# A change to a kernel

A Trainium2 kernel in Tile for eight cores. Each change is traced through the code before it is run; then its result is given, and at the end why.

## The inputs

From the reference program:

~~~python
D_MODEL = 1024
BATCH = 1
SEQ = 2048
DEPTH = 1
HEAD_DIM = 64
N_ATTN_HEADS = 8
N_KV_HEADS = 2
N_GMLP_GROUPS = 8
GMLP_GROUP_DIM = 64
ATTN_WIDTH = N_ATTN_HEADS * HEAD_DIM
KV_WIDTH = N_KV_HEADS * HEAD_DIM
GMLP_WIDTH = N_GMLP_GROUPS * GMLP_GROUP_DIM
MIX_WIDTH = ATTN_WIDTH + GMLP_WIDTH
IN_WIDTH = ATTN_WIDTH + 2 * KV_WIDTH + 2 * GMLP_WIDTH
WINDOW = 128
BLOCK = 128
CHUNK = 128
N_BUCKETS = 32
MAX_DISTANCE = 128
D_FF = -(-8 * D_MODEL // (3 * 256)) * 256
ALPHA = (2 * DEPTH) ** 0.25
BETA = (8 * DEPTH) ** -0.25
LN_EPS = 1e-5
NEG_INF = -1e30
kernel_name = "hymba_gmlp_swa_sink_deepnorm_adaln"
_first_inputs = setup_float32
_narrow_inputs = setup_float32
~~~

The reference program's inputs, by name, type and shape, before any split over the cores:

~~~text
x: bfloat16 [1, 2048, 1024]
c: bfloat16 [1, 1024]
rel_bias: bfloat16 [32, 8]
w_ada: bfloat16 [1, 1024, 6144]
b_ada: bfloat16 [1, 6144]
w_in: bfloat16 [1, 1024, 1792]
b_in: bfloat16 [1, 1792]
attn_sinks: bfloat16 [1, 8]
gmlp_ln_g: bfloat16 [1, 512]
gmlp_ln_b: bfloat16 [1, 512]
gmlp_w_s: bfloat16 [1, 8, 128, 128]
gmlp_b_s: bfloat16 [1, 8, 128]
attn_out_g: bfloat16 [1, 512]
gmlp_out_g: bfloat16 [1, 512]
w_out: bfloat16 [1, 1024, 1024]
ln1_g: bfloat16 [1, 1024]
ln1_b: bfloat16 [1, 1024]
w_gate_up: bfloat16 [1, 1024, 5632]
w_down: bfloat16 [1, 2816, 1024]
ln2_g: bfloat16 [1, 1024]
ln2_b: bfloat16 [1, 1024]
~~~

## The kernel

This version passes the check below.

~~~python
import math
import numpy as np
import ml_dtypes
import concourse.bass as bass
import concourse.tile as tile
from concourse import mybir
from concourse.libnrt import ArmIdentity
from concourse.replica_groups import get_dma_mask_from_physical
BF = mybir.dt.bfloat16
F32 = mybir.dt.float32
ALU = mybir.AluOpType
ACT = mybir.ActivationFunctionType
AX = mybir.AxisListType
D = 1024
KC = 8
FF = 2816
NF = 22
ALPHA = 2.0 ** 0.25
EPS = 1e-5
NEG = -1e30
GROUPS = [list(range(8))]
LOGICAL = {a.logical: a for a in (ArmIdentity(k, n=128) for k in range(128))}
CORES = ("core_a", "core_b", "hbm")
def input_shard_spec():
    return {"c": (None, CORES), "w_ada": (None, CORES, None)}
def _bucket(n):
    n = np.maximum(np.asarray(n), 0)
    nf = np.maximum(n, 16).astype(np.float32)
    large = 16 + (np.log(nf / np.float32(16)) / math.log(8.0) * 16).astype(np.int32)
    large = np.minimum(large, 31)
    return np.where(n < 16, n, large)
def _consts():
    bf = ml_dtypes.bfloat16
    sq = np.zeros((128, 256), np.float32)
    sq[:, 0:128] = np.eye(128)
    sq[:, 128:256] = np.triu(np.ones((128, 128)))
    small = np.zeros((40, 384 + 512 + 4 + 512), np.float32)
    for k in range(384):
        d = k - 127
        small[_bucket(d) if 0 <= d < 128 else 32, k] = 1.0
    for g in range(8):
        small[g, 384 + g * 64 : 384 + (g + 1) * 64] = 1.0
        small[32 + g, 384 + g * 64 : 384 + (g + 1) * 64] = 1.0
    for r in range(36):
        small[r, 896 + r % 4] = 1.0
        small[r, 900 + (r % 4) * 128 : 900 + (r % 4 + 1) * 128] = 1.0
    small[36, 898:900] = 1.0
    halo = np.zeros((8, 1), np.float32)
    halo[0, 0] = NEG
    return sq.astype(bf), small.astype(bf), halo
def kernel(tc, ins, outs):
    nc = tc.nc
    out = outs[0]
    sq_np, small_np, halo_np = _consts()
    sq_d = nc.inline_tensor(sq_np, name="csq")
    small_d = nc.inline_tensor(small_np, name="csmall")
    halo_d = nc.inline_tensor(halo_np, name="chalo")
    def row(name, lo=0, n=None):
        a = ins[name][0:1, :]
        return a if n is None else a[:, lo : lo + n]
    def dap(name, off, ap):
        return bass.AP(ins[name], off, ap)
    SYNC = mybir.DependencyInfo(mybir.DependencyClass.Sync, mybir.DependencyReason.DATA)
    def after(inst, gate):
        tc.add_manual_dep(inst.ins, gate.ins.name, SYNC, reason="load order")
        return inst
    bulk = []
    def load(dst, src, gate=None, depth=3):
        d = nc.sync.dma_start(out=dst, in_=src)
        if gate is not None:
            after(d, gate)
        elif len(bulk) >= depth:
            after(d, bulk[-depth])
        bulk.append(d)
        return d
    with (
        tc.tile_pool(name="pers", bufs=1) as pp,
        tc.tile_pool(name="wg", bufs=8) as pwg,
        tc.tile_pool(name="wo", bufs=1) as pwo,
        tc.tile_pool(name="zz", bufs=2) as pz,
        tc.tile_pool(name="sm", bufs=2) as psm,
        tc.tile_pool(name="ps", bufs=8, space=bass.MemoryType.PSUM) as pps,
        tc.tile_pool(name="dr", bufs=1, space=bass.MemoryType.DRAM) as pdr,
        tc.manual_schedule(),
    ):
        def bank(dt=F32, n=None, name="bank"):
            return pps.tile([128, n or (512 if dt == F32 else 1024)], dt, name=name, tag="bank")
        early = tc.tile_pool(name="early", bufs=1)
        pe_ = early.__enter__()
        cT = pp.tile([128, 1], BF, name="cT")
        nc.sync.dma_start(out=cT[:], in_=dap("c", 0, [[1, 128], [1, 1]]))
        wadaA = pwg.tile([128, 2048], BF, name="wadaA", tag="wgu")
        nc.scalar.dma_start(out=wadaA[:], in_=ins["w_ada"][0, :, 0:2048])
        brow = pp.tile([33, 1024], BF, name="brow")
        nc.scalar.dma_start(out=brow[0:33:32, :], in_=dap("b_in", 768, [[0, 2], [1, 1024]]))
        sq = pp.tile([128, 256], BF, name="sq")
        nc.scalar.dma_start(out=sq[:], in_=sq_d[:, :])
        ident = sq[:, 0:128]
        triu = sq[:, 128:256]
        small = pp.tile([40, 1412], BF, name="small")
        sc = pp.tile([128, 1], BF, name="sc")
        nc.scalar.activation(sc[:], cT[:], ACT.Silu)
        pid = nc.sync.partition_id()
        own = pid * 256
        x = pp.tile([128, 2, 1024], BF, name="x")
        nc.sync.dma_start(out=x[:], in_=ins["x"][0, bass.ds(own, 256), :].rearrange("(b p) d -> p b d", p=128))
        nc.sync.dma_start(out=small[:], in_=small_d[:, :])
        recvA = pp.tile([37, 512], BF, name="recvA")
        nc.vector.memset(recvA[32:37, :], 1.0)
        recvB = [pp.tile([36, 512], BF, name=f"recvB{i}") for i in range(2)]
        nc.sync.dma_start(out=recvA[32:36, :], in_=dap("b_ada", 0, [[512, 4], [1, 512]]))
        ws = pwg.tile([128, 8, 128], BF, name="ws", tag="wgu")
        rel = pp.tile([33, 8], BF, name="rel")
        ones = pp.tile([33, 128], BF, name="ones")
        scr = pp.tile([128, 32], BF, name="scr")
        mhalf = pp.tile([128, 8], F32, name="mhalf")
        nc.vector.memset(mhalf[:], -0.5)
        warm_act = pp.tile([128, 8], BF, name="warm_act")
        nc.vector.memset(rel[32:33, :], NEG)
        nc.vector.memset(ones[:], 1.0)
        nc.sync.dma_start(out=rel[0:32, :], in_=ins["rel_bias"][:, :])
        bq = pp.tile([128, 6], BF, name="bq")
        nc.vector.tensor_copy(scr[:], sc[:].to_broadcast([128, 32]))
        def ada_mm(src):
            p = bank(name="ada")
            for j in range(4):
                nc.tensor.matmul(p[32 * j : 32 * j + 32, :], scr[:], src[:, 512 * j : 512 * j + 512],
                                 start=True, stop=True, tile_position=(0, 32 * j))
            return p
        modA = pe_.tile([128, 512], BF, name="modA")
        pA = [bank(name="ada") for _ in range(2)]
        for h in range(2):
            for j in range(4):
                nc.tensor.matmul(pA[h][32 * j : 32 * j + 32, 0:256], scr[:], wadaA[:, 512 * j + 256 * h : 512 * j + 256 * h + 256],
                                 start=True, stop=True, tile_position=(0, 32 * j))
        nc.vector.tensor_copy(modA[:, 0:256], pA[0][:, 0:256])
        gateA = nc.scalar.activation(modA[:, 256:512], pA[1][:, 0:256], ACT.Copy)
        with tc.collective(replica_groups=GROUPS, shared_outs=[recvA[0:32, :]], sems=1) as cc:
            (s0,) = cc.sems
            inc = cc.remote_dma_broadcast_einops(recvA[0:32, :], modA[0:128:32, :], remote_sem=s0,
                                                 repeat="R j f -> S (R j) f")
            cc.wait_inc(s0, inc, acquire=[recvA[0:32, :]])
        kvT = pe_.tile([128, 3, 256], BF, name="kvT")
        collB = tc.collective(replica_groups=GROUPS, shared_outs=[recvB[0][0:32], recvB[1][0:32], kvT[:, 0]], sems=3)
        ccB = collB.__enter__()
        winv = ins["w_in"][0].rearrange("(k p) n -> p k n", p=128)
        win = pe_.tile([128, KC, 1792], BF, name="win")
        wadaB = pwg.tile([128, 2, 2048], BF, name="wadaB", tag="wgu")
        wadaBv = ins["w_ada"][0, :, 2048:6144].rearrange("p (s n) -> p s n", s=2)
        wo = pwo.tile([128, KC, 1024], BF, name="wo", tag="wo")
        H0, H1 = slice(0, 4), slice(4, 8)
        load(win[:, :, 512:768], winv[:, :, 512:768], gate=gateA)
        nc.sync.dma_start(out=bq[:, 4:6], in_=dap("b_in", 512, [[1, 128], [128, 2]]))
        load(win[:, H0, 1280:1792], winv[:, H0, 1280:1792])
        load(win[:, H1, 1280:1792], winv[:, H1, 1280:1792])
        nc.sync.dma_start(out=bq[0:64, 0:4], in_=dap("b_in", 0, [[1, 64], [64, 4]]))
        nc.sync.dma_start(out=bq[64:128, 0:4], in_=dap("b_in", 256, [[1, 64], [64, 4]]))
        hT = pe_.tile([128, KC, 256], BF, name="hT")
        def x_transpose(b):
            p = bank(BF, name="xTp")
            src = x[:, b, :]
            for k in range(KC):
                nc.tensor.transpose(p[:, k * 128 : (k + 1) * 128], src[:, k * 128 : (k + 1) * 128], ident)
            return p
        def modulate(eng, dst, src, k):
            if eng is nc.scalar:
                nc.scalar.activation(dst, src, ACT.Identity, scale=mA[:, 8 + k : 9 + k], bias=mA[:, k : k + 1])
            else:
                nc.vector.tensor_scalar(dst, src, mA[:, 8 + k : 9 + k], mA[:, k : k + 1], ALU.mult, ALU.add)
        def warm(n):
            p = bank(name="warm")
            for _ in range(n):
                nc.tensor.matmul(p[:, 0:256], ident, sq[:], start=True, stop=True)
        def bias_pair(what):
            ps = [bank(name="pg") for _ in range(2)]
            for b in range(2):
                nc.tensor.matmul(ps[b][:], ones[32 * b : 32 * b + 1, :], brow[32 * b : 32 * b + 1, what * 512 : what * 512 + 512],
                                 start=True, stop=False, tile_position=(32 * b, 0))
            return ps
        pgv = bias_pair(1)
        warm(4)
        pxt = [x_transpose(b) for b in range(2)]
        pm = bank(name="pmA")
        pmv = pm[:, 0:16].rearrange("p (i j) -> p i j", i=4)
        for i in range(4):
            nc.tensor.matmul(pmv[:, i, :], recvA[:, i * 128 : (i + 1) * 128], small[0:37, 896:900], start=True, stop=True)
        mA = pp.tile([128, 16], F32, name="mA")
        pmr = pm[:, 0:16].rearrange("p (i j) -> p j i", i=4)
        mAv = mA[:].rearrange("p (j i) -> p j i", j=4)
        nc.vector.tensor_copy(mAv[:], pmr[:])
        for k in range(KC):
            ks = slice(k * 128, (k + 1) * 128)
            modulate(nc.vector, hT[:, k, 0:128], pxt[0][:, ks], k)
            if k < 6:
                modulate(nc.scalar, hT[:, k, 128:256], pxt[1][:, ks], k)
        for k in (6, 7):
            modulate(nc.vector, hT[:, k, 128:256], pxt[1][:, k * 128 : k * 128 + 128], k)
        pb = bank(name="pbias")
        nc.tensor.matmul(pb[0:8, 0:384], rel[:], small[0:33, 0:384], start=True, stop=True)
        eb = pp.tile([8, 384], BF, name="eb")
        nc.vector.tensor_copy(eb[:], pb[0:8, 0:384])
        warm(1)
        edr = pdr.tile([8, 384], BF, name="edr")
        bkf = pp.tile([128, 2], F32, name="bkf")
        load(win[:, H0, 0:512], winv[:, H0, 0:512])
        nc.sync.dma_start(out=edr[:], in_=eb[:])
        hmask = pp.tile([128, 1], F32, name="hmask")
        nc.sync.dma_start(out=hmask[:], in_=halo_d[bass.ds(pid, 1), :].to_broadcast([128, 1]))
        sink = pp.tile([128, 8], BF, name="sink")
        nc.sync.dma_start(out=sink[:], in_=dap("attn_sinks", 0, [[0, 128], [1, 8]]))
        load(win[:, H1, 0:512], winv[:, H1, 0:512])
        bias = pe_.tile([128, 8, 3, 128], BF, name="bias")
        edr_ap = edr[:]
        nc.sync.dma_start(out=bias[:, :, 0:2, :], in_=bass.AP(edr_ap.tensor, edr_ap.offset, [[1, 128], [384, 8], [1, 256]]))
        load(wadaB[:, 0, :], wadaBv[:, 0, :])
        load(win[:, H0, 768:1280], winv[:, H0, 768:1280])
        bs = pp.tile([40, 128], BF, name="bs")
        lng = pp.tile([128, 2, 512], BF, name="lng")
        og = pp.tile([128, 8], BF, name="og")
        nc.sync.dma_start(out=recvB[0][32:36, :], in_=dap("b_ada", 2048, [[512, 4], [1, 512]]))
        def late_loads(gB):
            load(win[:, H1, 768:1280], winv[:, H1, 768:1280], gate=gB)
            nc.sync.dma_start(out=lng[:, 0, :], in_=dap("gmlp_ln_g", 0, [[0, 128], [1, 512]]))
            nc.sync.dma_start(out=lng[:, 1, :], in_=dap("gmlp_ln_b", 0, [[0, 128], [1, 512]]))
            nc.sync.dma_start(out=ws[:], in_=ins["gmlp_w_s"][0].rearrange("g t s -> t g s"))
            load(wo[:, 0:2, :], wov[:, 0:2, :])
            nc.sync.dma_start(out=og[:, 0:4], in_=dap("attn_out_g", 0, [[1, 128], [128, 4]]))
            nc.sync.dma_start(out=og[:, 4:8], in_=dap("gmlp_out_g", 0, [[1, 128], [128, 4]]))
            for o in (0, 32):
                nc.sync.dma_start(out=bs[o : o + 8, :], in_=ins["gmlp_b_s"][0])
            load(wo[:, 2:4, :], wov[:, 2:4, :])
            load(wadaB[:, 1, :], wadaBv[:, 1, :])
            nc.sync.dma_start(out=recvB[1][32:36, :], in_=dap("b_ada", 4096, [[512, 4], [1, 512]]))
            load(wo[:, 4:6, :], wov[:, 4:6, :])
        def late_loads2(gB):
            load(wo[:, 6:8, :], wov[:, 6:8, :], gate=gB)
            nc.sync.dma_start(out=l1c[:, 0, :], in_=dap("ln1_g", 0, [[1, 128], [128, 8]]))
            nc.sync.dma_start(out=l1c[:, 1, :], in_=dap("ln1_b", 0, [[1, 128], [128, 8]]))
            for g in range(8):
                load_wgu(pwg, g, tag="wgu")
                if g == 3:
                    load_rows("ln1_g", "ln1_b")
        wov = ins["w_out"][0].rearrange("(k p) n -> p k n", p=128)
        l1c = pp.tile([128, 2, 8], BF, name="l1c")
        wguv = ins["w_gate_up"][0].rearrange("(k p) n -> p k n", p=128)
        wgu = []
        def load_wgu(pool, g, **kw):
            t = pool.tile([128, KC, 512], BF, name=f"wgu{g}", **kw)
            load(t[:, :, 0:256], wguv[:, :, g * 256 : (g + 1) * 256])
            load(t[:, :, 256:512], wguv[:, :, FF + g * 256 : FF + (g + 1) * 256])
            wgu.append(t)
        lnb = {}
        def load_rows(*names):
            for nm in names:
                lnb[nm] = pp.tile([128, 1024], BF, name="bc_" + nm)
                nc.sync.dma_start(out=lnb[nm][:], in_=dap(nm, 0, [[0, 128], [1, 1024]]))
        def rsqrt(dst, src, eps, scale=None):
            n = src.shape[-1]
            t = psm.tile([128, 8], F32, name="rs", tag="rs")
            if scale is None:
                nc.vector.tensor_scalar(t[:, 0:n], src, eps, None, ALU.add)
            else:
                nc.vector.tensor_scalar(t[:, 0:n], src, scale, eps, ALU.mult, ALU.add)
            nc.gpsimd.tensor_tensor(dst, t[:, 0:n], mhalf[:, 0:n], ALU.pow)
        def proj_g(b, what, p, ks=range(KC)):
            lo = 768 + what * 512
            for k in ks:
                nc.tensor.matmul(p[:], hT[:, k, b * 128 : (b + 1) * 128], win[:, k, lo : lo + 512],
                                 start=False, stop=(k == KC - 1))
            return p
        def gelu(b, what, p):
            t = pe_.tile([128, 512], BF, name=f"gel{b}{what}")
            nc.scalar.activation(t[:], p[:], ACT.Gelu_apprx_tanh)
            return t
        def g3(t):
            return t[:].rearrange("p (g c) -> p g c", g=8)
        def bc64(t):
            return t[:].unsqueeze(2).to_broadcast([128, 8, 64])
        def gmlp_center(b, gv):
            gsum = psm.tile([128, 8], F32, name="gsum", tag="gsum")
            nc.vector.tensor_reduce(gsum[:], g3(gv), AX.X, ALU.add)
            mean = psm.tile([128, 8], F32, name="mean", tag="mean")
            nc.vector.tensor_scalar(mean[:], gsum[:], 1.0 / 64, None, ALU.mult)
            vn = pe_.tile([128, 512], BF, name=f"vn{b}")
            nc.gpsimd.tensor_tensor(g3(vn), g3(gv), bc64(mean), ALU.subtract)
            sqv = pe_.tile([128, 512], BF, name=f"sqv{b}")
            nc.gpsimd.tensor_tensor(sqv[:], vn[:], vn[:], ALU.mult)
            return vn, sqv
        def gmlp_rstd(vn, sqv):
            gvar = psm.tile([128, 8], F32, name="gvar", tag="gvar")
            nc.vector.tensor_reduce(gvar[:], g3(sqv), AX.X, ALU.add)
            grs = psm.tile([128, 8], F32, name="grs", tag="grs")
            rsqrt(grs[:], gvar[:], EPS, 1.0 / 64)
            return vn, grs
        def gmlp_affine(vn, grs):
            nc.gpsimd.tensor_tensor(g3(vn), g3(vn), bc64(grs), ALU.mult)
            nc.gpsimd.tensor_tensor(vn[:], vn[:], lng[:, 0, :], ALU.mult)
            nc.gpsimd.tensor_tensor(vn[:], vn[:], lng[:, 1, :], ALU.add)
        nc.vector.tensor_copy(bkf[:], bq[:, 4:6])
        pkv = [bank(name="pkv") for _ in range(2)]
        for k in range(KC):
            for w in range(2):
                nc.tensor.matmul(pkv[w][:, 0:256], win[:, k, 512 + w * 128 : 640 + w * 128], hT[:, k, :],
                                 start=(k == 0), stop=(k == KC - 1))
        nc.vector.tensor_scalar(kvT[:, 1:3, 0:128], pkv[0][:, 0:256].rearrange("p (b t) -> p b t", b=2), bkf[:, 0:1], None, ALU.add)
        nc.scalar.activation(kvT[:, 1:3, 128:256], pkv[1][:, 0:256].rearrange("p (b t) -> p b t", b=2),
                             ACT.Identity, bias=bkf[:, 1:2])
        nc.scalar.activation(warm_act[:], mhalf[:], ACT.Gelu_apprx_tanh)
        v = pe_.tile([128, 3, 2, 65], BF, name="v")
        nc.gpsimd.memset(v[:, :, :, 64:65], 1.0)
        for arm in tc.SwitchCoreId([mybir.EngineType.Pool], n=128):
            rank = arm.logical % 8
            nxt, prv = (LOGICAL[arm.logical - rank + (rank + d) % 8] for d in (1, 7))
            ccB.remote_dma(kvT[:, 0], kvT[:, 2], remote_sem=ccB.sems[2], pid=nxt.pa.pnc, routing_id=nxt.pa.rid,
                           dma_engine_mask=get_dma_mask_from_physical(arm.pa.phys, nxt.pa.phys))
            ccB.wait_inc(ccB.sems[2], get_dma_mask_from_physical(prv.pa.phys, arm.pa.phys).bit_count(), acquire=[kvT[:, 0]])
        for b in range(2):
            proj_g(b, 1, pgv[b])
        vb = [gelu(b, 1, pgv[b]) for b in range(2)]
        nc.scalar.activation(warm_act[:], mhalf[:], ACT.Exp)
        def v_transpose():
            p = bank(BF, name="vtp")
            for b in range(3):
                nc.tensor.transpose(p[:, b * 128 : (b + 1) * 128], kvT[:, b, 128:256], ident)
            return p
        def v_evac(p):
            nc.scalar.activation(v[:, :, :, 0:64], p[:, 0:384].rearrange("p (b g c) -> p b g c", b=3, g=2), ACT.Copy)
        nsink = pp.tile([128, 8], F32, name="nsink")
        bqf = pp.tile([128, 4], F32, name="bqf")
        nc.vector.tensor_scalar(bqf[:], bq[:, 0:4], 0.125, None, ALU.mult)
        vc = [gmlp_center(b, vb[b]) for b in range(2)]
        nc.vector.tensor_scalar(nsink[:].rearrange("p (i g u) -> p g i u", g=2, i=2),
                                sink[:].rearrange("p (g i u) -> p g i u", g=2, i=2), -1.0, None, ALU.mult)
        ogf = pp.tile([128, 8], F32, name="ogf")
        qT = pe_.tile([128, 4, 256], BF, name="qT")
        def proj_q(i):
            p = bank(name="pq")
            for k in range(KC):
                for g in range(2):
                    c = (i + 4 * g) * 64
                    nc.tensor.matmul(p[64 * g : 64 * g + 64, 0:256], win[:, k, c : c + 64], hT[:, k, :],
                                     start=(k == 0), stop=(k == KC - 1), tile_position=(0, 64 * g))
            nc.scalar.activation(qT[:, i, :], p[:, 0:256], ACT.Identity, bias=bqf[:, i : i + 1], scale=0.125)
        gbc = pp.tile([128, 2, 1024], BF, name="gbc")
        modB = pe_.tile([128, 2, 512], BF, name="modB")
        def ada_b(s):
            p = ada_mm(wadaB[:, s, :])
            gB = nc.scalar.activation(modB[:, s, :], p[:], ACT.Copy)
            inc = ccB.remote_dma_broadcast_einops(recvB[s][0:32], modB[0:128:32, s, :], remote_sem=ccB.sems[s],
                                                  repeat="R j f -> S (R j) f")
            ccB.wait_inc(ccB.sems[s], inc, acquire=[recvB[s][0:32]])
            if s == 1:
                collB.__exit__(None, None, None)
            return gB
        def gate_rows(w, s, j0, eng):
            for h in range(2):
                p = bank(name="pgb")
                nc.tensor.matmul(p[:], small[0:36, 900 + (j0 + h) * 128 : 1028 + (j0 + h) * 128], recvB[s][:, :],
                                 start=True, stop=True)
                dst = gbc[:, w, h * 512 : (h + 1) * 512]
                if eng is nc.vector:
                    nc.vector.tensor_scalar(dst, p[:], 1.0 / ALPHA, None, ALU.mult)
                else:
                    nc.scalar.activation(dst, p[:], ACT.Copy, scale=1.0 / ALPHA)
        def fold(eng, k):
            eng.tensor_tensor(wo[:, k, :], wo[:, k, :], gbc[:, 0, :], ALU.mult)
        def columns2():
            pm = bank(name="pmB")
            pmv = pm[:, 0:32].rearrange("p (s i j) -> p s i j", s=2, i=4)
            for s in range(2):
                for i in range(4):
                    nc.tensor.matmul(pmv[:, s, i, :], recvB[s][:, i * 128 : (i + 1) * 128], small[0:36, 896:900], start=True, stop=True)
            return pm
        def columns2_out(pm):
            mB = pp.tile([128, 16], F32, name="mB")
            pmr = pm[:, 0:32].rearrange("p (s i j) -> p s j i", s=2, i=4)
            nc.vector.tensor_copy(mB[:, 0:8].rearrange("p (j i) -> p j i", j=2), pmr[:, 0, 2:4, :])
            nc.vector.tensor_scalar(mB[:, 8:16].rearrange("p (j i) -> p j i", j=2), pmr[:, 1, 0:2, :], 1.0, None, ALU.add)
            ab = pp.tile([128, 2, 8], F32, name="ab")
            nc.vector.tensor_tensor(ab[:, 0, :], l1c[:, 0, :], mB[:, 8:16], ALU.mult)
            nc.vector.tensor_tensor(ab[:, 1, :], l1c[:, 1, :], mB[:, 8:16], ALU.mult)
            nc.vector.tensor_tensor(ab[:, 1, :], ab[:, 1, :], mB[:, 0:8], ALU.add)
            return ab
        att = [dict(), dict()]
        def qk(b, i2):
            a = att[b]
            pts = a[i2] = [bank(name="lgA"), bank(name="lgB")]
            for u in range(2):
                i = i2 * 2 + u
                for half in range(2):
                    lo = 64 * half
                    nc.tensor.matmul(pts[half][:, u * 256 : (u + 1) * 256], qT[lo : lo + 64, i, b * 128 : (b + 1) * 128],
                                     kvT[lo : lo + 64, b : b + 2, 0:128], start=True, stop=True,
                                     tile_position=(lo, 0))
        def row_max(b, i2):
            a = att[b]
            pts = a[i2]
            if i2 == 0:
                for nm in ("rmax", "negm"):
                    a[nm] = psm.tile([128, 8], F32, name=nm, tag=nm)
                a["P"] = pe_.tile([128, 8, 256], BF, name=f"P{b}")
            rmax, negm = a["rmax"], a["negm"]
            bt = bias[:, :, 2::-2, ::-1] if b == 0 else bias[:, :, 1::-1, ::-1]
            for u in range(2):
                for half in range(2):
                    h, n = i2 * 2 + u + 4 * half, i2 * 4 + half * 2 + u
                    sl = pts[half][:, u * 256 : (u + 1) * 256].rearrange("p (s j) -> p s j", s=2)
                    nc.vector.tensor_tensor_reduce(sl, sl, bt[:, h], 1.0, NEG, ALU.add, ALU.max, rmax[:, n : n + 1])
            ns = slice(i2 * 4, i2 * 4 + 4)
            nc.vector.scalar_tensor_tensor(negm[:, ns], rmax[:, ns], -1.0, nsink[:, ns], ALU.mult, ALU.min)
        def exps(b, i2, halves=(0, 1)):
            a = att[b]
            pts = a[i2]
            for half in halves:
                for u in range(2):
                    h, n = i2 * 2 + u + 4 * half, i2 * 4 + half * 2 + u
                    nc.scalar.activation(a["P"][:, h, :], pts[half][:, u * 256 : (u + 1) * 256], ACT.Exp,
                                         bias=a["negm"][:, n : n + 1])
        def sink_exp(b):
            a = att[b]
            a["es"] = psm.tile([128, 8], F32, name="es", tag="es")
            def nat(t):
                return t[:].rearrange("p (i g u) -> p g i u", g=2, i=2)
            nc.vector.tensor_tensor(a["es"][:].rearrange("p (g i u) -> p g i u", g=2, i=2), nat(a["negm"]), nat(nsink), ALU.subtract)
            nc.scalar.activation(a["es"][:], a["es"][:], ACT.Exp)
        ORDER = [0, 1, 4, 5, 2, 3, 6, 7]
        def p_transpose(b, q4, eng):
            a = att[b]
            if q4 == 0:
                a["PT"] = pe_.tile([128, 8, 2, 128], BF, name=f"PT{b}")
            p = bank(BF, name="ptp")
            for n, h in enumerate(ORDER[q4 * 4 : q4 * 4 + 4]):
                for half in range(2):
                    o = (n * 2 + half) * 128
                    nc.tensor.transpose(p[:, o : o + 128], a["P"][:, h, half * 128 : (half + 1) * 128], ident)
            dst = a["PT"][:, q4 * 4 : q4 * 4 + 4].rearrange("p a b c -> p (a b c)")
            if eng is nc.vector:
                nc.vector.tensor_copy(dst, p[:])
            else:
                nc.scalar.activation(dst, p[:], ACT.Copy)
        def pv(b):
            pv_mm(b)
            return pv_out(b)
        def pv_mm(b):
            a = att[b]
            po = a["po"] = [bank(name="po") for _ in range(2)]
            for n, h in enumerate(ORDER):
                for half in range(2):
                    nc.tensor.matmul(po[h // 4][:, (h % 4) * 65 : (h % 4) * 65 + 65], a["PT"][:, n, half, :],
                                     v[:, b + half, h // 4, :], start=(half == 0), stop=(half == 1))
        def pv_out(b, between=None):
            a = att[b]
            po = a["po"]
            at = pe_.tile([128, 512], BF, name=f"at{b}")
            rinv = psm.tile([128, 8], F32, name="rinv", tag="rinv")
            pos = [po[g][:, 0:260].rearrange("p (h d) -> p h d", h=4) for g in range(2)]
            for g in range(2):
                nc.vector.tensor_tensor(rinv[:, g * 4 : g * 4 + 4], pos[g][:, :, 64], a["es"][:, g * 4 : g * 4 + 4], ALU.add)
            nc.vector.reciprocal(rinv[:], rinv[:])
            if between is not None:
                between()
            for g in range(2):
                nc.vector.tensor_tensor(g3(at)[:, g * 4 : g * 4 + 4], pos[g][:, :, 0:64],
                                        rinv[:, g * 4 : g * 4 + 4].unsqueeze(2).to_broadcast([128, 4, 64]), ALU.mult)
            return at
        wsT = pe_.tile([128, 8, 128], BF, name="wsT")
        mT = [pe_.tile([128, KC, 128], BF, name=f"mT{b}") for b in range(2)]
        junk = pe_.tile([128, 512], BF, name="junk")
        def square(w, t):
            ssq = psm.tile([128, 1], F32, name="ssq", tag=f"ssq{w}")
            nc.scalar.activation(junk[:], t[:], ACT.Square, accum_out=ssq[:])
            return ssq
        def rms_of(w, ssq):
            rms = psm.tile([128, 1], F32, name="rms", tag=f"rms{w}")
            rsqrt(rms[:], ssq[:], 512 * EPS)
            return rms
        def mix_scale(t, rms):
            nc.vector.tensor_scalar(t[:], t[:], rms[:], None, ALU.mult)
        def mix_T(b, w, t):
            p = [bank(BF, name="mtp") for _ in range(2)]
            for k in range(4):
                nc.tensor.transpose(p[k % 2][:, k * 128 : (k + 1) * 128], t[:, k * 128 : (k + 1) * 128], ident)
            return p
        def mix_evac(b, w, p):
            for k in range(4):
                kk = w * 4 + k
                srcp = p[k % 2][:, k * 128 : (k + 1) * 128]
                if k % 2:
                    nc.scalar.activation(mT[b][:, kk, :], srcp, ACT.Copy, scale=ogf[:, kk : kk + 1])
                else:
                    nc.vector.tensor_scalar(mT[b][:, kk, :], srcp, ogf[:, kk : kk + 1], None, ALU.mult)
        def mix_bias():
            ps = [bank(name="pmix") for _ in range(2)]
            for b in range(2):
                nc.tensor.matmul(ps[b][:], bs[32 * b : 32 * b + 8, :], small[32 * b : 32 * b + 8, 384:896], start=True, stop=True,
                                 tile_position=(32 * b, 0), skip_group_check=True)
            return ps
        def gmlp_mix(b, pg):
            vn = vg[b][0]
            for g in range(8):
                nc.tensor.matmul(pg[:, g * 64 : (g + 1) * 64], wsT[:, g, :], vn[:, g * 64 : (g + 1) * 64],
                                 start=False, stop=True, skip_group_check=True)
            return pg
        def gate(b, pg):
            gm = pe_.tile([128, 512], BF, name=f"gm{b}")
            nc.vector.tensor_tensor(gm[:], pg[:], ub[b][:], ALU.mult)
            return gm
        def ws_T():
            pws = bank(BF, name="wsp")
            for g in range(8):
                nc.tensor.transpose(pws[:, g * 128 : (g + 1) * 128], ws[:, g, :], ident)
            return pws
        def mask_ws(pws):
            nc.vector.tensor_tensor(wsT[:], pws[:].rearrange("p (g t) -> p g t", g=8),
                                    triu.unsqueeze(1).to_broadcast([128, 8, 128]), ALU.mult)
        h2T = pp.tile([128, KC, 256], BF, name="h2T")
        x1 = x
        def stats(b, pz2, h):
            if h == 0:
                sts[b] = psm.tile([128, 2, 6], F32, name="st", tag="st")
            nc.vector.bn_stats(sts[b][:, h, :], pz2[h][:])
        sts = {}
        def normalize(b, pz2, dst):
            st = sts[b]
            mv = psm.tile([128, 2], F32, name="mv", tag="mv")
            nc.vector.bn_aggr(mv[:], st[:].rearrange("p a b -> p (a b)"))
            rstd = psm.tile([128, 1], F32, name="rstd", tag="rstd")
            rsqrt(rstd[:], mv[:, 1:2], EPS / ALPHA ** 2)
            nmr = psm.tile([128, 1], F32, name="nmr", tag="nmr")
            nc.vector.scalar_tensor_tensor(nmr[:], mv[:, 0:1], -1.0, rstd[:], ALU.mult, ALU.mult)
            nc.scalar.activation(dst[:, 0:512], pz2[0][:], ACT.Identity, scale=rstd[:], bias=nmr[:])
            nc.vector.tensor_scalar(dst[:, 512:1024], pz2[1][:], mv[:, 0:1], rstd[:], ALU.subtract, ALU.mult)
        def outproj(b, ks, pz2, stop, halves=(0, 1)):
            for h in halves:
                hs = slice(h * 512, (h + 1) * 512)
                if not ks:
                    nc.tensor.matmul(pz2[h][:], ident, x[:, b, hs], start=True, stop=False)
                for k in ks:
                    nc.tensor.matmul(pz2[h][:], mT[b][:, k, :], wo[:, k, hs], start=False, stop=stop and k == ks[-1])
        def ln1(b, pz2):
            n1 = pz.tile([128, 1024], BF, name="n1", tag="n1")
            normalize(b, pz2, n1)
            return n1
        def ln1_T(b, n1):
            p = [bank(BF, name="h2p", n=256) for _ in range(4)]
            for k in range(KC):
                srcp = p[k // 2][:, (k % 2) * 128 : (k % 2 + 1) * 128]
                nc.tensor.transpose(srcp, n1[:, k * 128 : (k + 1) * 128], ident)
            for k in (0, 2, 1, 3, 4, 6, 5, 7):
                dst = h2T[:, k, b * 128 : (b + 1) * 128]
                srcp = p[k // 2][:, (k % 2) * 128 : (k % 2 + 1) * 128]
                if k & 2:
                    nc.scalar.activation(dst, srcp, ACT.Identity, bias=ab[:, 1, k : k + 1], scale=ab[:, 0, k : k + 1])
                else:
                    nc.vector.tensor_scalar(dst, srcp, ab[:, 0, k : k + 1], ab[:, 1, k : k + 1], ALU.mult, ALU.add)
        def residual(b, n1):
            nc.gpsimd.tensor_tensor(x1[:, b, :], n1[:], lnb["ln1_g"][:], ALU.mult)
            nc.gpsimd.tensor_tensor(x1[:, b, :], x1[:, b, :], lnb["ln1_b"][:], ALU.add)
        GM, AT = (4, 5, 6, 7), (0, 1, 2, 3)
        nc.scalar.activation(bias[:, :, 2, :], bias[:, :, 1, :], ACT.Identity, bias=hmask[:])
        proj_q(0)
        proj_q(1)
        qk(1, 0)
        row_max(1, 0)
        exps(1, 0, (0,))
        vg = [gmlp_rstd(*vc[0]), gmlp_rstd(*vc[1])]
        late_loads(ada_b(0))
        proj_q(2)
        gmlp_affine(*vg[0])
        gmlp_affine(*vg[1])
        qk(0, 0)
        proj_q(3)
        exps(1, 0, (1,))
        row_max(0, 0)
        pvt = v_transpose()
        exps(0, 0)
        qk(0, 1)
        v_evac(pvt)
        row_max(0, 1)
        qk(1, 1)
        exps(0, 1)
        row_max(1, 1)
        sink_exp(0)
        pu = bias_pair(0)
        proj_g(0, 0, pu[0])
        pws = ws_T()
        mask_ws(pws)
        exps(1, 1)
        gate_rows(0, 0, 0, nc.scalar)
        sink_exp(1)
        fold(nc.gpsimd, 0)
        p_transpose(0, 0, nc.vector)
        p_transpose(1, 0, nc.scalar)
        p_transpose(0, 1, nc.vector)
        for k in (2, 3, 5, 4):
            fold(nc.vector, k)
        nc.vector.tensor_scalar(ogf[:], og[:], math.sqrt(512.0), None, ALU.mult)
        fold(nc.gpsimd, 1)
        late_loads2(ada_b(1))
        proj_g(1, 0, pu[1])
        ub = [gelu(b, 0, pu[b]) for b in range(2)]
        at0 = pv(0)
        sqa0 = square(0, at0)
        p_transpose(1, 1, nc.vector)
        rmsa0 = rms_of(0, sqa0)
        fold(nc.gpsimd, 6)
        pgm = mix_bias()
        pg0 = gmlp_mix(0, pgm[0])
        gm0 = gate(0, pg0)
        sqg0 = square(1, gm0)
        pg1 = gmlp_mix(1, pgm[1])
        mix_scale(at0, rmsa0)
        def between():
            mix_evac(0, 0, mix_T(0, 0, at0))
            rms.append(rms_of(1, sqg0))
        rms = []
        z0 = [bank(name=f"z0{h}") for h in range(2)]
        pv_mm(1)
        outproj(0, (), z0, False)
        pm2 = columns2()
        at1 = pv_out(1, between)
        sqa1 = square(0, at1)
        gm1 = gate(1, pg1)
        sqg1 = square(1, gm1)
        mix_scale(gm0, rms[0])
        outproj(0, AT, z0, False)
        rmsa1 = rms_of(0, sqa1)
        mix_evac(0, 1, mix_T(0, 1, gm0))
        z1 = [bank(name=f"z1{h}") for h in range(2)]
        outproj(1, (), z1, False)
        rmsg1 = rms_of(1, sqg1)
        fold(nc.vector, 7)
        mix_scale(at1, rmsa1)
        outproj(0, GM, z0, True, (0,))
        stats(0, z0, 0)
        mix_scale(gm1, rmsg1)
        mix_evac(1, 0, mix_T(1, 0, at1))
        outproj(0, GM, z0, True, (1,))
        stats(0, z0, 1)
        mix_evac(1, 1, mix_T(1, 1, gm1))
        nc.scalar.activation(warm_act[:], mhalf[:], ACT.Silu)
        n10 = ln1(0, z0)
        ab = columns2_out(pm2)
        outproj(1, AT, z1, False)
        outproj(1, GM, z1, True, (0,))
        ln1_T(0, n10)
        outproj(1, GM, z1, True, (1,))
        stats(1, z1, 0)
        stats(1, z1, 1)
        early.__exit__(None, None, None)
        with tc.tile_pool(name="late", bufs=1, reuse_waits="tile") as pl:
            for g in range(8, 11):
                load_wgu(pl, g)
            wd = pl.tile([128, NF, 1024], BF, name="wd")
            wdv = ins["w_down"][0].rearrange("(f p) n -> p f n", p=128)
            for f in range(0, NF, 2):
                load(wd[:, f : f + 2, :], wdv[:, f : f + 2, :])
            actT = pl.tile([128, NF, 256], BF, name="actT")
            def ffn(f, lo, hi):
                n = hi - lo
                t = wgu[f // 2]
                o = (f % 2) * 128
                p = bank(name="pgu")
                for w in range(2):
                    for k in range(KC):
                        nc.tensor.matmul(p[:, w * n : (w + 1) * n], t[:, k, w * 256 + o : w * 256 + o + 128],
                                         h2T[:, k, lo:hi], start=(k == 0), stop=(k == KC - 1))
                sg = psm.tile([128, 256], BF, name="sg", tag="sg")
                nc.scalar.activation(sg[:, 0:n], p[:, 0:n], ACT.Silu)
                nc.vector.tensor_tensor(actT[:, f, lo:hi], sg[:, 0:n], p[:, n : 2 * n], ALU.mult)
            NB0 = 5
            n11 = ln1(1, z1)
            residual(0, n10)
            residual(1, n11)
            for f in range(NB0):
                ffn(f, 0, 128)
                if f == 2:
                    ln1_T(1, n11)
            for f in range(NB0):
                ffn(f, 128, 256)
            for f in range(NB0, NF):
                ffn(f, 0, 256)
                if f == 8:
                    gate_rows(1, 1, 2, nc.scalar)
                if f >= 13:
                    for c in range((f - 13) * 22 // 9, (f - 12) * 22 // 9):
                        nc.vector.tensor_tensor(wd[:, c, :], wd[:, c, :], gbc[:, 1, :], ALU.mult)
            comb = {}
            for n in (64, 32):
                T = 128 // n
                c = comb[n] = pp.tile([128, 128], F32, name=f"comb{n}")
                nc.vector.tensor_tensor(c[:, 0:n], ident[:, 0:n], ident[:, n : 2 * n], ALU.add)
                for q in range(2, T):
                    nc.vector.tensor_tensor(c[:, 0:n], c[:, 0:n], ident[:, q * n : (q + 1) * n], ALU.add)
                nc.vector.tensor_scalar(c[:, 0:n], c[:, 0:n], 1.0 / T, None, ALU.mult)
            SUBS = ((0, 64), (64, 64), (128, 64), (192, 32), (224, 32))
            evs = [pwg.tile([128, 8, 1024 * n // 128], BF, name=f"ev{o}", tag="wgu") for o, n in SUBS]
            affine = {}
            for n in (64, 32):
                w = 1024 * n // 128
                t = affine[n] = pwg.tile([128, 2, w], BF, name=f"aff{n}", tag="wgu")
                for a, nm in enumerate(("ln2_g", "ln2_b")):
                    nc.sync.dma_start(out=t[:, a, :], in_=dap(nm, 0, [[w, 128 // n], [0, n], [1, w]]))
            xr = {}
            for si in range(2):
                o, n = SUBS[si]
                w = 1024 * n // 128
                xr[si] = pl.tile([128, w], BF, name=f"xr{o}")
                for q in range(128 // n):
                    nc.sync.dma_start(out=xr[si][q * n : (q + 1) * n, :], in_=x1[o % 128 : o % 128 + n, o // 128, q * w : (q + 1) * w])
            def store(t, token, n, r0, r1):
                w = 1024 * n // 128
                for q in range(128 // n):
                    nc.sync.dma_start(out=bass.AP(out, (token + 256 * r0) * 1024 + q * w, [[1024, n], [256 * 1024, r1 - r0], [1, w]]),
                                      in_=t[q * n : (q + 1) * n, r0:r1])
            def send(cc, sem, t, token, n):
                w = 1024 * n // 128
                for arm in tc.SwitchCoreId([mybir.EngineType.Pool, mybir.EngineType.SP], n=128):
                    rank = arm.logical % 8
                    if rank:
                        dst = LOGICAL[arm.logical - rank]
                        mask = get_dma_mask_from_physical(arm.pa.phys, dst.pa.phys)
                        cc.remote_dma(t[:, rank, :], t[:, 0, :], remote_sem=sem, pid=dst.pa.pnc,
                                      routing_id=dst.pa.rid, dma_engine_mask=mask)
                    else:
                        cc.wait_entry_barrier(synchronizes=[])
                        inc = 0
                        for r in range(1, 8):
                            peer = LOGICAL[arm.logical + r]
                            inc += get_dma_mask_from_physical(peer.pa.phys, arm.pa.phys).bit_count()
                        cc.wait_inc(sem, inc, acquire=[t[:, 1:8, :]])
                        store(t, token, n, 0, 8)
            with tc.collective(replica_groups=GROUPS, shared_outs=[e[:] for e in evs], sems=len(SUBS)) as cc:
                pzs = {}
                def down(si, f0, f1):
                    o, n = SUBS[si]
                    w = 1024 * n // 128
                    if f0 <= 0 and si not in pzs:
                        pzs[si] = bank(name=f"pe{o}")
                    first = 0 if si in xr else -1
                    for f in range(max(f0, first), f1):
                        for q in range(128 // n):
                            cs = slice(q * w, (q + 1) * w)
                            if f < 0:
                                st_, mv_ = ident[:, o % 128 : o % 128 + n], x1[:, o // 128, cs]
                            else:
                                st_, mv_ = actT[:, f, o : o + n], wd[:, f, cs]
                            nc.tensor.matmul(pzs[si][q * n : (q + 1) * n, 0:w], st_, mv_, start=(f == first), stop=(f == NF - 1),
                                             tile_position=(0, q * n))
                def finish(si):
                    o, n = SUBS[si]
                    w = 1024 * n // 128
                    zz = pzs[si][:, 0:w]
                    if si in xr:
                        z = psm.tile([128, 512], F32, name="z1", tag="z1")
                        nc.vector.tensor_tensor(z[:, 0:w], zz, xr[si][:], ALU.add)
                        zz = z[:, 0:w]
                    st = psm.tile([128, 6], F32, name="st1", tag="st1")
                    nc.vector.bn_stats(st[:], zz)
                    mv = psm.tile([128, 2], F32, name="mv1", tag="mv1")
                    nc.vector.bn_aggr(mv[:], st[:])
                    nc.vector.scalar_tensor_tensor(mv[:, 1:2], mv[:, 0:1], mv[:, 0:1], mv[:, 1:2], ALU.mult, ALU.add)
                    pc = bank(name="pc")
                    for q in range(128 // n):
                        nc.tensor.matmul(pc[q * n : (q + 1) * n, 0:2], comb[n][:, 0:n], mv[:], start=True, stop=True,
                                         tile_position=(0, q * n))
                    ms = psm.tile([128, 4], F32, name="ms1", tag="ms1")
                    nc.vector.tensor_copy(ms[:, 0:2], pc[:, 0:2])
                    nc.vector.scalar_tensor_tensor(ms[:, 2:3], ms[:, 0:1], -1.0, ms[:, 0:1], ALU.mult, ALU.mult)
                    nc.vector.tensor_scalar(ms[:, 2:3], ms[:, 2:3], ms[:, 1:2], EPS / ALPHA ** 2, ALU.add, ALU.add)
                    nc.gpsimd.tensor_tensor(ms[:, 3:4], ms[:, 2:3], mhalf[:, 0:1], ALU.pow)
                    t = psm.tile([128, 512], F32, name="t1", tag="t1")
                    nc.vector.scalar_tensor_tensor(t[:, 0:w], zz, ms[:, 0:1], affine[n][:, 0, :], ALU.subtract, ALU.mult)
                    nc.vector.scalar_tensor_tensor(evs[si][:, 0, :], t[:, 0:w], ms[:, 3:4], affine[n][:, 1, :], ALU.mult, ALU.add)
                    send(cc, cc.sems[si], evs[si], o, n)
                down(0, -1, NF)
                for si in range(1, len(SUBS)):
                    fin = {(64, 64): 9, (64, 32): 10, (32, 32): 10}[SUBS[si - 1][1], SUBS[si][1]]
                    down(si, -1, fin)
                    finish(si - 1)
                    down(si, fin, NF)
                finish(len(SUBS) - 1)
~~~

## The check

Each version is built for the chip and then run in the instruction-level simulator with its race detector on. The run must end, and the outputs must be finite and agree with the reference within bounds. A version can fail by a data race, a semaphore race, a deadlock, NaN or inf, wrong values, a read of memory that it has not written, or a refusal by the build. The simulator fills memory that was never written with NaN and refuses most reads of bytes that still belong to an earlier tile. Tile gives a tile its slot at its first write; tiles of one tag take their slots in the order in which the code first writes them, while other ready work may be reordered; a deadlock over slots is found when the kernel is built.

## Change 1, to the kernel above

~~~diff
--- before.py
+++ after.py
@@ -203,12 +203,12 @@
         edr = pdr.tile([8, 384], BF, name="edr")
         bkf = pp.tile([128, 2], F32, name="bkf")
         load(win[:, H0, 0:512], winv[:, H0, 0:512])
+        load(win[:, H1, 0:512], winv[:, H1, 0:512])
         nc.sync.dma_start(out=edr[:], in_=eb[:])
         hmask = pp.tile([128, 1], F32, name="hmask")
         nc.sync.dma_start(out=hmask[:], in_=halo_d[bass.ds(pid, 1), :].to_broadcast([128, 1]))
         sink = pp.tile([128, 8], BF, name="sink")
         nc.sync.dma_start(out=sink[:], in_=dap("attn_sinks", 0, [[0, 128], [1, 8]]))
-        load(win[:, H1, 0:512], winv[:, H1, 0:512])
         bias = pe_.tile([128, 8, 3, 128], BF, name="bias")
         edr_ap = edr[:]
         nc.sync.dma_start(out=bias[:, :, 0:2, :], in_=bass.AP(edr_ap.tensor, edr_ap.offset, [[1, 128], [384, 8], [1, 256]]))
@@ -218,22 +218,22 @@
         lng = pp.tile([128, 2, 512], BF, name="lng")
         og = pp.tile([128, 8], BF, name="og")
         nc.sync.dma_start(out=recvB[0][32:36, :], in_=dap("b_ada", 2048, [[512, 4], [1, 512]]))
+        nc.sync.dma_start(out=lng[:, 0, :], in_=dap("gmlp_ln_g", 0, [[0, 128], [1, 512]]))
+        nc.sync.dma_start(out=lng[:, 1, :], in_=dap("gmlp_ln_b", 0, [[0, 128], [1, 512]]))
         def late_loads(gB):
             load(win[:, H1, 768:1280], winv[:, H1, 768:1280], gate=gB)
-            nc.sync.dma_start(out=lng[:, 0, :], in_=dap("gmlp_ln_g", 0, [[0, 128], [1, 512]]))
-            nc.sync.dma_start(out=lng[:, 1, :], in_=dap("gmlp_ln_b", 0, [[0, 128], [1, 512]]))
             nc.sync.dma_start(out=ws[:], in_=ins["gmlp_w_s"][0].rearrange("g t s -> t g s"))
-            load(wo[:, 0:2, :], wov[:, 0:2, :])
+            load(wo[:, 2:4, :], wov[:, 2:4, :])
             nc.sync.dma_start(out=og[:, 0:4], in_=dap("attn_out_g", 0, [[1, 128], [128, 4]]))
             nc.sync.dma_start(out=og[:, 4:8], in_=dap("gmlp_out_g", 0, [[1, 128], [128, 4]]))
             for o in (0, 32):
                 nc.sync.dma_start(out=bs[o : o + 8, :], in_=ins["gmlp_b_s"][0])
-            load(wo[:, 2:4, :], wov[:, 2:4, :])
             load(wadaB[:, 1, :], wadaBv[:, 1, :])
             nc.sync.dma_start(out=recvB[1][32:36, :], in_=dap("b_ada", 4096, [[512, 4], [1, 512]]))
-            load(wo[:, 4:6, :], wov[:, 4:6, :])
+            load(wo[:, 0:2, :], wov[:, 0:2, :])
         def late_loads2(gB):
-            load(wo[:, 6:8, :], wov[:, 6:8, :], gate=gB)
+            load(wo[:, 4:6, :], wov[:, 4:6, :], gate=gB)
+            load(wo[:, 6:8, :], wov[:, 6:8, :])
             nc.sync.dma_start(out=l1c[:, 0, :], in_=dap("ln1_g", 0, [[1, 128], [128, 8]]))
             nc.sync.dma_start(out=l1c[:, 1, :], in_=dap("ln1_b", 0, [[1, 128], [128, 8]]))
             for g in range(8):
@@ -282,9 +282,9 @@
             mean = psm.tile([128, 8], F32, name="mean", tag="mean")
             nc.vector.tensor_scalar(mean[:], gsum[:], 1.0 / 64, None, ALU.mult)
             vn = pe_.tile([128, 512], BF, name=f"vn{b}")
-            nc.gpsimd.tensor_tensor(g3(vn), g3(gv), bc64(mean), ALU.subtract)
+            nc.vector.tensor_tensor(g3(vn), g3(gv), bc64(mean), ALU.subtract)
             sqv = pe_.tile([128, 512], BF, name=f"sqv{b}")
-            nc.gpsimd.tensor_tensor(sqv[:], vn[:], vn[:], ALU.mult)
+            nc.vector.tensor_tensor(sqv[:], vn[:], vn[:], ALU.mult)
             return vn, sqv
         def gmlp_rstd(vn, sqv):
             gvar = psm.tile([128, 8], F32, name="gvar", tag="gvar")
@@ -557,15 +557,16 @@
             nc.gpsimd.tensor_tensor(x1[:, b, :], n1[:], lnb["ln1_g"][:], ALU.mult)
             nc.gpsimd.tensor_tensor(x1[:, b, :], x1[:, b, :], lnb["ln1_b"][:], ALU.add)
         GM, AT = (4, 5, 6, 7), (0, 1, 2, 3)
-        nc.scalar.activation(bias[:, :, 2, :], bias[:, :, 1, :], ACT.Identity, bias=hmask[:])
+        nc.gpsimd.tensor_scalar(bias[:, :, 2, :], bias[:, :, 1, :], hmask[:], None, ALU.add)
         proj_q(0)
         proj_q(1)
         qk(1, 0)
+        vg = [gmlp_rstd(*vc[0])]
         row_max(1, 0)
+        proj_q(2)
+        late_loads(ada_b(0))
         exps(1, 0, (0,))
-        vg = [gmlp_rstd(*vc[0]), gmlp_rstd(*vc[1])]
-        late_loads(ada_b(0))
-        proj_q(2)
+        vg.append(gmlp_rstd(*vc[1]))
         gmlp_affine(*vg[0])
         gmlp_affine(*vg[1])
         qk(0, 0)
~~~

### Trace

1. The hunks in order.
 - Load hunk: `load(win[:, H1, 0:512], ...)` moves ahead of the `edr`, `hmask` and `sink` DMAs on the sync queue.
 - Late-load hunk: both `lng` DMAs move out of `late_loads` and lose their place behind the gate. In `late_loads`, `wo[:, 2:4]` now comes first and `wo[:, 0:2]` last. `wo[:, 4:6]` leaves `late_loads` and becomes the gated first load of `late_loads2`, with `wo[:, 6:8]` ungated behind it.
 - `gmlp_center` hunk: the subtract and the square move from `nc.gpsimd` to `nc.vector`.
 - Main hunk: the `bias[:, :, 2, :]` write moves from `nc.scalar` to `nc.gpsimd.tensor_scalar`. `gmlp_rstd(*vc[0])` moves before `row_max(1, 0)`. `proj_q(2)` and `ada_b(0)` precede `exps(1, 0, (0,))`. `gmlp_rstd(*vc[1])` follows the exps.

2. The `win` load. The bulk list is: 0 = `512:768`, 1 and 2 = the `1280:1792` halves, 3 = `H0 0:512`, 4 = `H1 0:512`, 5 = `wadaB[:, 0]`, 6 = `H0 768:1280`. Load 4 is still load 4 and waits on `bulk[-3]`, load 1. Does the sync queue stall on something behind it? Load 1 was issued earlier and needs no compute engine. The `edr` store only comes one DMA later, after `eb`, and its reader (the `bias` DMA) still follows it. This closes on `after(d, bulk[-depth])`, which only ever points backwards.

3. The `lng` loads. `lng` is a `pp` tile with `bufs=1` and its own name, so no earlier tile has to give up the slot. Its reader is `gmlp_affine`, later in the text. Both writes come earlier than before, so the reads stay covered.

4. The `wo` loads, by chunk. `late_loads(ada_b(0))` now issues: 7 = `win H1 768:1280` (gated), 8 = `wo[:, 2:4]` behind load 5, 9 = `wadaB[:, 1]` behind 6, 10 = `wo[:, 0:2]` behind 7. `late_loads2(ada_b(1))` issues 11 = `wo[:, 4:6]` (gated on the second modB copy) and 12 = `wo[:, 6:8]` behind `bulk[-3]`, load 9. No wait points forward, so the load chain by itself does not hang.

5. Who reads each chunk, and when? The readers before the output projection are the folds: `eng.tensor_tensor(wo[:, k, :], wo[:, k, :], gbc[:, 0, :], ALU.mult)`, which read and write chunk k in place. In text order:
 - `fold(nc.gpsimd, 0)` follows `sink_exp(1)`. Chunk 0 is in load 10, already traced. Covered.
 - `for k in (2, 3, 5, 4): fold(nc.vector, k)` runs next. Trips 1 and 2, k = 2 and 3, are covered by load 8. Trip 3, k = 5, needs `wo[:, 4:6]`, which is load 11. Trip 4, k = 4, needs the same load.
 - `fold(nc.gpsimd, 1)` is covered by load 10.
 - Then comes `late_loads2(ada_b(1))`, the call that issues load 11.
 - `fold(nc.gpsimd, 6)` and `fold(nc.vector, 7)` come after it and have load 12.

6. Is there any other writer of chunks 4 and 5 before that loop? `wo` is one tile, `pwo.tile([128, KC, 1024], BF, name="wo", tag="wo")`, in a pool of its own. Its only writers are the `load(wo...)` lines and the folds. The old line `load(wo[:, 4:6, :], wov[:, 4:6, :])` in `late_loads` was the one that covered k = 5 and k = 4, and the diff removes it. Dependencies follow the order in which accesses are traced, so the fold of k = 5 has no producer to wait for; load 11 is instead a later write, ordered behind the fold as write-after-read.

 Bytes: each chunk is 1024 × 2 = 2048 B per partition, so partition bytes 8192 to 12287 of `wo` are unwritten at that moment. The tile already has its slot, since load 8 is its first write. The folds of 5 and 4 therefore read never-written, NaN-filled bytes.

7. What would follow if that read were let through? The product is NaN and goes back into chunks 5 and 4. Load 11 then overwrites both with raw `w_out` rows, and no later fold touches them. `outproj` over `GM = (4, 5, 6, 7)` would use two chunks lacking the gate factor. Wrong values are only the downstream consequence; the unwritten read comes first.

8. `gmlp_center` on Vector. The operands `vn`, `gv`, `sqv` (bf16) and `mean` (fp32, broadcast) are all in SBUF and start at partition 0. The Trainium skill's page on the Vector engine warns of two SBUF inputs starting in different quadrants; here both start in quadrant 0. Consecutive Vector reads of `vn` get Tile's semaphores. Sound.

9. The `bias` write on GpSimd. Input, output and the `[128, 1]` fp32 `hmask` are in SBUF, so the Trainium skill's PSUM page, which bars GpSimd from PSUM, is not offended. It reads block 1, filled by the `bias` DMA, and writes block 2, read by `row_max(0, 0)` via `2::-2`. The write still precedes that reader in the text, and `hmask` is loaded earlier. Legal as far as the lines show.

10. Reordering around `ada_b(0)`. Could the Pool's wait for `ccB.sems[0]` meet a cycle? The modB copy on Scalar now sits behind the evacuations of q0, q1 and q2, which need `win`, `hT` and `bqf` only. The second `pow` sits behind the Pool's wait, and its consumers are `gmlp_affine` on the same queue. No core's broadcast depends on that second `pow`. The semaphore and its increment are untouched.

11. PSUM and small slots. With `lgA`, `lgB`, `pq` and `ada` live, four of eight banks are in use; `pgv` was freed by `gelu` before. `lgA` is drained by `exps(1, 0, (0,))`, `lgB` by the half-1 exps, neither needed to obtain a bank first. `gvar`, `grs` and `rs` still have two tiles each for `bufs=2`. No slot cycle appears.

12. Weighing. The fault of steps 5 and 6 is certain on every schedule: the Vector folds of k = 5 and k = 4 precede the only load of their bytes. Nothing earlier fails. The forecast is a read of never-written memory, ahead of NaN or wrong values as its consequences.

Verdict before the run: it reads memory that it has not written, or goes out of bounds (chance of passing: 3 in 100).

### Result

The version read memory that it had not written, or went out of bounds.

~~~text
concourse.bass_interp.WorkerFailure: Worker process crashed during simulation: 1 (exit code 1), 2 (exit code 1), 3 (exit code 1), 4 (exit code 1), 6 (exit code 1), 7 (exit code 1), 8 (exit code 1)
Worker 1 raised RuntimeError: Attempt to read data for sbuf tensor wo_175 (id: 27) accessed memory that's uninitialized
(The other workers' errors are in this exception's `raised`, and on stderr.)
~~~

## Trying a fix

Steps 5 and 6 found this fault: the tensor `wo_175` of worker 1's message is their tile `wo`. The message names no columns. A repair has to load chunks 4 and 5 before their folds; `late_loads` suits, since only the move into `late_loads2` was wrong.

~~~diff
--- before.py
+++ after.py
@@ -232,7 +232,7 @@
             nc.sync.dma_start(out=recvB[1][32:36, :], in_=dap("b_ada", 4096, [[512, 4], [1, 512]]))
             load(wo[:, 0:2, :], wov[:, 0:2, :])
+            load(wo[:, 4:6, :], wov[:, 4:6, :])
         def late_loads2(gB):
-            load(wo[:, 4:6, :], wov[:, 4:6, :], gate=gB)
-            load(wo[:, 6:8, :], wov[:, 6:8, :])
+            load(wo[:, 6:8, :], wov[:, 6:8, :], gate=gB)
             nc.sync.dma_start(out=l1c[:, 0, :], in_=dap("ln1_g", 0, [[1, 128], [128, 8]]))
             nc.sync.dma_start(out=l1c[:, 1, :], in_=dap("ln1_b", 0, [[1, 128], [128, 8]]))
~~~

Every fold now follows a load of its chunk: 2 and 3, 0 and 1, 4 and 5 in `late_loads`, 6 and 7 in `late_loads2`. The restored load waits for `bulk[-3]`, the load of `wo[:, 2:4]`, so no wait points forward, and no tile or byte is added. The remaining risk is a fault hidden so far in the moved `ada_b(0)`, the GpSimd `bias` write or the Vector centring; their traced order shows none. Chance of passing: 90 in 100.

The patched version passed the check.

The run confirms that loading chunks 4 and 5 in `late_loads` removes the unwritten read; the version was not run on a chip. The patch cures the fault. It gives up part of the change: `wo[:, 4:6]` no longer waits for the second `modB` copy, and `wo[:, 6:8]` is gated again. Running the folds of 5 and 4 after `late_loads2(ada_b(1))` would also put them after their load. No kept hunk was tested alone.

## Why change 1 failed

Tile can order a read only after writes already traced; a load traced after the folds becomes a later write held behind them. The rule is how Tile tracks accesses; the message shows only the unwritten read of `wo`. In the kernel before the change, the load of `wo[:, 4:6, :]` inside `late_loads(ada_b(0))` preceded the fold loop.

A chip would be harmed too (not run): by the code, the late load would overwrite both chunks with raw `w_out` rows.

The trace in hindsight. Steps 5 and 6 decided it: the readers of chunks 5 and 4 listed against the only remaining load, and the search for another writer. Step 10 is false in "The second `pow` sits behind the Pool's wait": `ccB.wait_inc(ccB.sems[s], inc, acquire=[recvB[s][0:32]])` does not ask for blocking, so it executes nothing and holds no engine; later accesses of `recvB[s][0:32]` wait. No Pool wait for that count stands there, so its question about a cycle had no object. Step 11 is false for `rs` in "two tiles each": `rsqrt` makes a tile of that tag at each of its eight calls over the kernel, two from `gmlp_rstd`, four from `rms_of` and two from `normalize`; only `gvar` and `grs` have two. The load indices 7 to 12, the `bulk[-3]` partners and the byte range recount correctly. The step 7 consequences were not run in the simulator, which stopped earlier. The patched version keeps the moves of steps 8, 9 and 10 and passes with them.

To carry over. When a load moves from one deferred helper to another, list every reader of its chunks, in place or not, between the two call sites; a reader traced before the load gets no wait for it.
